# A change to a kernel

A Trainium2 kernel in Tile. Each change is traced through the code before it is run; then its result is given, and at the end why.

## The inputs

From the reference program:

~~~python
D_MODEL = 1024
BATCH = 1
SEQ = 4096
DEPTH = 1
MIX_WIDTH = D_MODEL
A_WIDTH = MIX_WIDTH // 2
A_HEADS = 4
A_HEAD_DIM = A_WIDTH // A_HEADS
CHUNK = 128
CONV_K = 5
B_WIDTH = MIX_WIDTH - A_WIDTH
B_HEAD_DIM = 64
B_Q_HEADS = B_WIDTH // B_HEAD_DIM
B_KV_HEADS = 2
Q_PER_KV = B_Q_HEADS // B_KV_HEADS
WINDOW = 128
BLOCK = 128
N_BUCKETS = 32
MAX_DISTANCE = 128
EPS = 1e-6
NEG_INF = -1e30
IN_COLS = (2 * A_WIDTH + A_WIDTH + A_WIDTH + A_WIDTH + 4 * A_HEADS
           + B_WIDTH + 2 * B_KV_HEADS * B_HEAD_DIM + B_WIDTH)
kernel_name = 'hybrid_mlstm_swa_parallel_heads'
_drawn_inputs = setup_inputs
def setup_inputs(seed: int = 0) -> dict:
    key = jax.random.key(seed)
    ks = jax.random.split(key, 12)
    f32 = jnp.float32
    x = jax.random.normal(ks[0], (BATCH, SEQ, D_MODEL), f32)
    norm_w = 1.0 + 0.02 * jax.random.normal(ks[1], (DEPTH, D_MODEL), f32)
    w_in = jax.random.normal(ks[2], (DEPTH, D_MODEL, IN_COLS), f32) * (D_MODEL ** -0.5)
    conv_w = jax.random.normal(ks[3], (DEPTH, CONV_K, 2 * A_WIDTH), f32) * (CONV_K ** -0.5)
    conv_b = 0.02 * jax.random.normal(ks[4], (DEPTH, 2 * A_WIDTH), f32)
    ig_b = 0.1 * jax.random.normal(ks[5], (DEPTH, 2 * A_HEADS), f32)
    fg_b = (jnp.tile(jnp.linspace(3.0, 6.0, A_HEADS, dtype=f32), 2)[None, :]
            + 0.1 * jax.random.normal(ks[6], (DEPTH, 2 * A_HEADS), f32))
    gate_b = jnp.concatenate([ig_b, fg_b], axis=-1)
    mhn_w = 1.0 + 0.02 * jax.random.normal(ks[7], (DEPTH, A_WIDTH), f32)
    sink = 0.5 * jax.random.normal(ks[8], (DEPTH, B_Q_HEADS), f32)
    rel_bias = 0.5 * jax.random.normal(ks[9], (N_BUCKETS, B_Q_HEADS), f32)
    w_out = jax.random.normal(ks[10], (DEPTH, MIX_WIDTH, D_MODEL), f32) * (MIX_WIDTH ** -0.5)
    final_norm_w = 1.0 + 0.02 * jax.random.normal(ks[11], (D_MODEL,), f32)
    return {'x': x, 'norm_w': norm_w, 'w_in': w_in, 'conv_w': conv_w, 'conv_b': conv_b,
            'gate_b': gate_b, 'mhn_w': mhn_w, 'sink': sink, 'rel_bias': rel_bias,
            'w_out': w_out, 'final_norm_w': final_norm_w}
def setup_inputs(seed=0):
    import zlib
    import numpy as np
    out = dict(_drawn_inputs(seed))
    spreads = {}
    factors = {'norm_w': 3.337,
     'conv_b': 46.183,
     'mhn_w': 23.536,
     'sink': 64.0,
     'rel_bias': 3.081,
     'final_norm_w': 8.004}
    for name, (base, spread) in spreads.items():
        noise = np.random.default_rng([zlib.crc32(name.encode()), seed]).standard_normal(out[name].shape)
        drawn = base * np.exp(spread * noise) if base else spread * noise
        out[name] = jnp.asarray(drawn.astype(out[name].dtype))
    for name, factor in factors.items():
        out[name] = (out[name] * factor).astype(out[name].dtype)
    return out
~~~

## The kernel

This version passes the check below. Parts that the changes do not touch are left out, as marked.

~~~python
import math
from contextlib import ExitStack
import numpy as np
import concourse.bass as bass
import concourse.tile as tile
from concourse import mybir
from concourse.masks import make_identity
F32 = mybir.dt.float32
F32R = mybir.dt.float32r
BF16 = mybir.dt.bfloat16
AF = mybir.ActivationFunctionType
ALU = mybir.AluOpType
PSUM = bass.MemoryType.PSUM
DRAM = bass.MemoryType.DRAM
S = 4096
D = 1024
KT = 8
NH = 4
NCH = 32
EPS = 1e-6
BIG = 1e30
EV = 400
BUCKET_STARTS = [0, 1, 2, 3, 4, 5, 6, 7, 8, 12, 16, 23, 32, 46, 64, 91]
def f32(ap):
    return ap.bitcast(F32)
class Ctx:
    pass
def setup(nc, tc, A, es):
    c = Ctx()
    c.nc, c.tc, c.A, c.es = nc, tc, A, es
    c.cp = es.enter_context(tc.tile_pool(name="const", bufs=1))
    c.wp = es.enter_context(tc.tile_pool(name="wgt", bufs=12))
# ... lines 33 to 39 stand in the diff
    def psum(nb):
        if c.psum_es is not None:
            c.psum_es.close()
        c.psum_es = ExitStack()
        c.nb = nb
        pp.append(c.psum_es.enter_context(tc.tile_pool(name=f"psum{len(pp)}", bufs=1, space=PSUM, reuse_waits="tile")))
    c.psum = psum
    psum(nb)
    c.xT_d = dp.tile([KT // 2, 128, 4, S], F32, name="xT_d")
    c.at_d = dp.tile([NCH, 128, 512], F32, name="at_d")
    c.bv_d = dp.tile([8, 32, 512], F32, name="bv_d")
    c.m_d = dp.tile([2, NCH, NH, 128], F32, name="m_d")
    c.w_d = dp.tile([2, NCH, NH, 128], F32, name="w_d")
    c.q_d = dp.tile([NCH, 128, 512], F32, name="q_d")
    c.k_d = dp.tile([NCH, 128, 512], F32, name="k_d")
    c.kf_d = dp.tile([NCH, 128, 516], F32, name="kf_d")
    c.v_d = dp.tile([NCH, 128, 516], F32, name="v_d")
    c.cb_d = dp.tile([NCH, 128, 516], F32, name="cb_d")
    c.rs_d = dp.tile([16, 256], F32, name="rs_d")
    c.r_d = dp.tile([NCH, 2, 4, 128], F32, name="r_d")
    c.bt_d = dp.tile([4, 128, 2, 512], F32, name="bt_d")
    c.y_d = dp.tile([NCH, 128, KT, 128], F32, name="y_d")
    c.xo_d = dp.tile([NCH // 2, 2, 128, 4, 256], F32, name="xo_d")
    c.x0_d = dp.tile([2, 2, 128, 4, 256], F32, name="x0_d")
    c.wt_d = dp.tile([7, 2, 128, 2, 2, 512], F32, name="wt_d")
    c.ident = c.cp.tile([128, 128], F32, name="ident")
    make_identity(nc, c.ident)
    c.nw = c.cp.tile([128, KT], F32, name="nw")
    c.nhalf = c.cp.tile([128, 4], F32, name="nhalf")
    nc.gpsimd.memset(c.nhalf, -0.5)
    c.gbias = c.wp.tile([128, 512 + 4 * 320], F32, tag="w8", name="G")
    G = c.gbias[:, 0:512].rearrange("p (a b h n) -> p a b h n", a=2, b=2, h=NH)
    c.GI, c.GF = G[:, 0], G[:, 1]
    c.R = c.cp.tile([128, NCH, 2, 4], F32, name="R")
    c.dup = c.cp.tile([128, 4, 2, 128], F32R, tag="td", name="dup")
    return c
def xtile(c, shape, dt, name):
    return c.xp.tile(shape, dt, tag="x4", name=name)
def wtile(c, shape, name):
    return c.wp.tile(shape, F32R, tag="w8", name=name)
def stage(c, src, nk, ncol, name):
    st = xtile(c, [128, nk, ncol], F32, name)
    c.nc.sync.dma_start(st, src)
    return st
def load_split(c, dst_h, dst_l, src, k0, nk, ncol, name, scales=None, st=None):
    nc = c.nc
    st = stage(c, src, nk, ncol, name) if st is None else st
    for k in range(nk):
        s = (c.nw if scales is None else scales)[:, k0 + k:k0 + k + 1]
        nc.scalar.activation(dst_h[:, k, :], st[:, k, :], AF.Copy, scale=s)
        nc.vector.scalar_tensor_tensor(dst_l[:, k, :], st[:, k, :], s, f32(dst_h[:, k, :]),
                                       ALU.mult, ALU.subtract)
def win_src(c, k0, nk, c0, ncol):
    return c.A["w_in"][k0 * 128:(k0 + nk) * 128, c0:c0 + ncol].rearrange("(k p) n -> p k n", p=128)
def behind(c, ins):
    return c.tc.issue_after(ins.ins) if ins is not None else ExitStack()
def cost(w, f):
    f.cost = w
    return f
def interleave(fill, pieces):
    cum = np.cumsum([0.0] + [getattr(f, "cost", 1.0) for f in fill])
    done = 0
    for i, p in enumerate(pieces):
        while done < len(fill) and cum[done + 1] <= cum[-1] * i / len(pieces) + 1e-6:
            fill[done]()
            done += 1
        p()
    for f in fill[done:]:
        f()
def place(fill, pieces):
    cum = np.cumsum([0.0] + [getattr(f, "cost", 1.0) for f in fill])
    done = 0
    for at, p in sorted(pieces, key=lambda z: z[0]):
        while done < len(fill) and cum[done + 1] <= cum[-1] * at + 1e-6:
            fill[done]()
            done += 1
        p()
    for f in fill[done:]:
        f()
def three_k(nc, out, ops, first, last):
# ... lines 120 to 126 left out
def pass1(c):
    nc, tc, A = c.nc, c.tc, c.A
    NB = 16
    with ExitStack() as es:
# ... lines 131 to 196 left out
        def norm_rows(b, after=None):
# ... lines 198 to 210 left out
        def spread(b):
# ... lines 212 to 214 left out
            if b == 3:
                ps = c.ps("b", [128, 256], "rsp")
                for i in range(2):
                    nc.tensor.matmul(ps[:, i * 128:i * 128 + 128], RS3[0][:, i:i + 1].broadcast_to([128, 128]), c.ident,
                                     start=True, stop=True)
                LAST["rsb"] = nc.scalar.copy(RSB[b], ps)
# ... lines 221 to 285 left out
        def bias_tables():
            bps = c.ps("c", [128, 512], "bps")
# ... lines 288 to 304 left out
        KK, Q, V, XT, ST = {}, {}, {}, {}, {}
        def att_a(sl, g):
# ... lines 307 to 314 left out
            lo, hi = max(jl, 64 * half), min(jr, 320 + 64 * half)
            if g == 0:
                ST[sl] = []
            ps = ST[sl]
            ng, rs = c.NG[:, kv, n, :], c.R[:, n, kv, :]
            sp = c.ps("a", [128, 384], f"sp{sl}_{g}")
            qt = qb[kv * 2 + m][:, qc // 64 + half].rearrange("p z q -> p (z q)")
            for z in range(2):
                nc.tensor.matmul(sp[:, lo:hi], qt, kk[:, kv, z, col - 128 + lo:col - 128 + hi],
                                 start=(z == 0), stop=(z == 1))
            s = SB[(2 * sl + m) % 6][:, 256 * half + lo:256 * half + hi]
            nc.vector.tensor_tensor_reduce(out=s, in0=sp[:, lo:hi],
                                           in1=bias[0][:, kv * 2 + m, lo - 64 * half:hi - 64 * half],
                                           op0=ALU.add, op1=ALU.min, scale=-1.0,
                                           scalar=nsink[:, kv, half, m:m + 1], accum_out=ng[:, g:g + 1])
            ps.append(s)
            if g < 3:
                return
            for g in range(4):
                LAST["act"] = nc.scalar.activation(ps[g], ps[g], AF.Exp, scale=-1.0, bias=ng[:, g:g + 1],
                                                   accum_out=rs[:, g:g + 1])
        def sinks():
            for kv in range(2):
# ... lines 338 to 341 left out
                nc.vector.tensor_add(c.R[:, :, kv, :], c.R[:, :, kv, :], ng)
# ... lines 343 to 350 left out
        def att_t(sl, i):
            n = sl // 2
            ends = ((n > 0) * (0,) + (n < NCH - 1) * (1,))
            tp = c.ps("b", [128, 512], f"tp{sl}_{i}")
# ... lines 355 to 372 left out
        def att_o(sl, i):
            n, kv = sl // 2, sl % 2
            ends = ((n > 0) * (0,) + (n < NCH - 1) * (1,))
            if i == 0:
                OP[sl] = c.ps("c", [128, 512], f"op{sl}")
# ... lines 378 to 417 left out
        def transposes(b):
            xs = [x_in[2 * b], x_in[2 * b + 1]]
            XT[b] = []
            def unit(kk):
                tp = c.ps("pj", [128, 2, 256], f"xtp{b}_{kk}")
# ... lines 423 to 435 left out
        def kproj(b):
            R = {}
            def unit(k, j):
                if k == 0 and j == 0:
                    R["x"] = views(b)
                    R["p"] = c.ps("pj", [128, 256], f"kp{b}")
                (xh, xl), kp = R["x"], R["p"]
# ... lines 443 to 462 left out
        def vproj(b):
            R = {}
            def unit(i, k):
                n = 2 * b + i
                if k == 0:
                    R["x"] = views(b)
                    R[i] = c.ps("pj", [128, 2, 144], f"vp{n}")
                (xh, xl), vp = R["x"], R[i]
# ... lines 471 to 494 left out
        def qproj(b):
            R = {}
            Q[b] = []
            def unit(m, k, j):
                if k == 0 and j == 0:
                    R["x"] = views(b)
                    R[m] = c.ps("pj", [128, 256], f"qp{b}_{m}")
                (xh, xl), qp = R["x"], R[m]
# ... lines 503 to 538 left out
        def v2_units(ns):
            c.v2, T, R = {}, {}, {}
            def unit(n, k, j):
                if k == 0 and j == 0:
                    R[n] = c.ps("pj", [128, 512], f"v2p{n}")
# ... lines 544 to 548 left out
                nc.tensor.matmul(R[n], a, c.w2[0][k // 2][:, k % 2, m, :], start=(k == 0 and j == 0),
# ... lines 550 to 553 left out
                nc.scalar.copy(t[:, :, 0:128], R[n].rearrange("p (h d) -> p h d", h=NH))
# ... lines 555 to 683 left out
def gate2(c, wk):
    nc, tri = c.nc, c.tri
    gp = c.ps("b", [128, 4, 128], "gp")
# ... lines 687 to 701 left out
def gate3(c, wk):
    nc = c.nc
    cl, cm, a, b = c.g
    rp = c.ps("b", [1, 4, 128], "rp")
# ... lines 706 to 724 left out
def rnorm(c):
    nc = c.nc
    with behind(c, c.abv):
        nc.vector.reciprocal(c.R, c.R)
    tp = c.ps("b", [128, 2, 128], "rtp")
    for i in range(2):
        nc.tensor.transpose(tp[:, i, :], c.R[:, 16 * i:16 * i + 16].rearrange("p n a g -> p (n a g)"), c.ident)
# ... lines 732 to 735 left out
def gate4(c):
    nc = c.nc
    cl, cm, a, b, ml, dec, one = c.g
    mp = c.ps("b", [128, 4], "mp")
# ... lines 740 to 742 left out
    dp = c.ps("b", [128, 256], "dp")
# ... lines 744 to 763 left out
def gate5(c):
    nc = c.nc
    a, gt = c.g
    for i in (1, 0, 3):
        tp = c.ps("b", [128, 2, 128], f"tm{i}")
# ... lines 769 to 777 left out
def load_xt(c, b, off, name, k):
    nc = c.nc
    t0 = b * 512
    lo = max(t0 - off, 0)
    z = lo - (t0 - off)
# ... lines 783 to 785 left out
    nc.sync.dma_start(f32(t[:, :, z:]), c.xT_d[k // 2, :, 2 * (k % 2):2 * (k % 2) + 2, lo:t0 + 512])
# ... lines 787 to 791 left out
def pass2(c):
    nc, tc, A = c.nc, c.tc, c.A
    with ExitStack() as es:
# ... lines 795 to 809 left out
        nc.gpsimd.memset(C0, 0.0)
        CB, HL, XB = {NCH - 1: C0}, {}, {}
        c.late = {}
        VS, KTS, WV, KF, US = dict(c.v2), {}, {}, {}, {}
        def xv(b, k, lo, hi):
            if b < 7:
                return XB[b][k][:, 0, lo:hi], XB[b][k][:, 1, lo:hi]
            i, lo, hi = (14, lo, hi) if hi <= 258 else (15, lo - 256, hi - 256)
            t = c.x7[i][k // 2][:, k % 2]
            return t[:, 0, lo:hi], t[:, 1, lo:hi]
        def sunit(i):
            T = {}
            def load():
                T["u"] = xtile(c, [128, 4, 256], F32, f"u{i}")
                nc.gpsimd.dma_start(T["u"], c.xo_d[0, i])
            def sums():
                T["h"] = xtile(c, [128, 4, 256], F32R, f"uh{i}")
                nc.scalar.copy(T["h"], T["u"])
            def low():
                nc.gpsimd.dma_start(c.x0_d[i, 0], f32(T["h"]))
                nc.vector.tensor_tensor(out=T["u"].bitcast(F32R), in0=T["u"], in1=f32(T["h"]), op=ALU.subtract)
            return load, sums, low, lambda: nc.gpsimd.dma_start(c.x0_d[i, 1], T["u"])
        def wunit(z):
            t, g = divmod(z, 4)
            T = {}
            def store(x, a):
                nc.gpsimd.dma_start(c.wt_d[:, t // 2, :, t % 2, a, g * 128:g * 128 + 128].rearrange("i p f -> p i f"), x)
            def load():
                u = T["u"] = xtile(c, [128, 8, 128], F32, f"wu{t}_{g}")
                for k, sl in ((t, slice(0, 8, 7)), (t + 4, slice(4, 6))):
                    src = A["w_in"][k * 128:k * 128 + 128, 1536:2560].rearrange("p (e f) -> p e f", e=2)
                    nc.gpsimd.dma_start(u[:, sl, :], src[:, :, g * 128:g * 128 + 128])
            def sums():
                u = T["u"]
                for k, sl in ((t, slice(0, 8, 7)), (t + 4, slice(4, 6))):
                    nc.scalar.activation(u[:, sl, :], u[:, sl, :], AF.Copy, scale=c.nw[:, k:k + 1])
                nc.vector.tensor_sub(u[:, 2], u[:, 7], u[:, 0])
                nc.vector.tensor_sub(u[:, 1], u[:, 5], u[:, 2])
                nc.vector.tensor_sub(u[:, 3], u[:, 5], u[:, 7])
                nc.vector.tensor_sub(u[:, 6], u[:, 4], u[:, 1])
                h = T["h"] = xtile(c, [128, 7, 128], F32R, f"wh{t}_{g}")
                nc.scalar.copy(h, u[:, 0:7])
            def low():
                u, h = T["u"], T["h"]
                store(f32(h), 0)
                nc.vector.tensor_tensor(out=u[:, 0:7].bitcast(F32R), in0=u[:, 0:7], in1=f32(h), op=ALU.subtract)
            return load, sums, low, lambda: store(T["u"][:, 0:7], 1)
        def punit(b):
            T = {}
            def load():
                T["x"] = [xtile(c, [128, 4, 256], F32, f"xs{b}_{h}") for h in range(2)]
                T["r"] = xtile(c, [128, 256], F32, f"rs{b}")
                for h in range(2):
                    nc.gpsimd.dma_start(T["x"][h], A["xt"][b, :, 4 * h:4 * h + 4, :])
                nc.gpsimd.dma_start(T["r"], c.rs_d[b].partition_broadcast(128))
            def scale():
                for x in T["x"]:
                    nc.vector.tensor_tensor(out=x, in0=x, in1=T["r"].unsqueeze(1).broadcast_to([128, 4, 256]), op=ALU.mult)
            def store():
                for h in range(2):
                    nc.gpsimd.dma_start(c.xo_d[b, h], T["x"][h])
            return load, scale, lambda: block_sums(nc.vector, T["x"]), store
        UNITS = [lambda z=z: wunit(z) for z in range(16)]
        for b in range(3):
            UNITS.insert(4 * b, lambda b=b: punit(b))
        UNITS[12:12] = [lambda i=i: sunit(i) for i in range(2)]
        SIDE = {}
        def side(b):
            if not 0 < b < 7:
                return
            if b not in SIDE:
                SIDE[b] = [0, [UNITS.pop(0)() for _ in range(4 if b > 3 else 3)]]
            t = SIDE[b][0]
            SIDE[b][0] += 1
            for z, u in enumerate(SIDE[b][1]):
                for d, f in zip((0, 3, 4, 5), u):
                    if ((0, 0, 4, 6) if b > 3 else (0, 0, 3))[z] + d == t:
                        with behind(c, c.kfs):
                            f()
        def vproj(n):
# ... lines 890 to 896 stand in the diff
                nc.tensor.matmul(vp, a, wv[k // 2][:, k % 2, m, :], start=(k == 0 and j == 0),
                                 stop=(k == KT - 1 and j == 2))
                if k < KT - 1 or j < 2:
                    return
                vt = c.slot([128, NH, 129], F32, f"v2_{n}")
                nc.gpsimd.memset(vt[:, :, 128:129], 1.0)
                nc.scalar.copy(vt[:, :, 0:128], vp.rearrange("p (h d) -> p h d", h=NH))
                nc.sync.dma_start(c.v_d[n], vt.rearrange("p h d -> p (h d)"))
                VS[n] = vt
            return [(lambda k=k, j=j: unit(k, j)) for k in range(KT) for j in range(3)]
        def qkproj(b, m):
            w = wk_ if m >= 4 else wq
            h = m % 4
            cs = slice(h * 128, h * 128 + 128)
            parts = ((0, 258), (258, 514)) if b == 7 else ((0, 512),)
            R = {}
            def unit(lo, hi, k, j):
# ... lines 914 to 920 stand in the diff
                nc.tensor.matmul(up[:, 0:hi - lo], w[k // 2][:, k % 2, a, cs], x, start=(k == 0 and j == 0),
                                 stop=(k == KT - 1 and j == 2))
                if k < KT - 1 or j < 2:
                    return
                nc.scalar.copy(U[:, lo:hi], up[:, 0:hi - lo])
                if hi != parts[-1][1]:
                    return
                if m == 4 and b:
                    HL[b] = wk.tile([128, 8, 4], F32, tag="hl", bufs=2, name=f"hl{b}")
                if b == 7:
                    nc.gpsimd.memset(U[:, 514:516], 0.0)
                else:
                    nc.gpsimd.tensor_copy(U[:, 512:516], HL[b + 1][:, m, :])
                if b:
                    nc.gpsimd.tensor_copy(HL[b][:, m, :], U[:, 0:4])
                cm = (h + 4) if m >= 4 else h
                acc = c.slot([128, 512], F32, f"qk{b}_{m}")
                c.ucopy = nc.scalar.activation(acc, U[:, 0:512], AF.Identity, bias=cb[:, cm:cm + 1], scale=cw[:, cm, 0:1])
                for t in range(1, 5):
                    nc.vector.scalar_tensor_tensor(acc, U[:, t:t + 512], cw[:, cm, t:t + 1], acc, ALU.mult, ALU.add)
                def finish():
                    th = c.slot([128, 512], F32, f"th{b}_{m}")
                    c.qth = nc.scalar.activation(th, acc, AF.Tanh)
                    nc.vector.scalar_tensor_tensor(acc, th, 1.0, acc, ALU.add, ALU.mult)
                    dst = c.k_d if m >= 4 else c.q_d
                    q = nc.gpsimd if b == 7 and m < 4 else nc.sync
                    q.dma_start(dst[4 * b:4 * b + 4, :, h * 128:h * 128 + 128].rearrange("n p t -> p n t"),
                                      acc.rearrange("p (n t) -> p n t", n=4))
                    if m >= 4:
                        KTS[b, h] = acc
                if m > 3 or m in (0, 3) and b:
                    c.late[m] = finish
                else:
                    finish()
            return [[[(lambda z=z: unit(*z)) for z in [(lo, hi, k, j) for j in range(3)]] for k in range(KT)]
                    for lo, hi in parts]
        def flat(parts):
            return [u for p in parts for k in p for u in k]
        def last_two(b):
            p2, p3 = qkproj(b, 2), qkproj(b, 3)
            out = flat(p2[:-1]) + flat(p3[:-1])
            for k in range(KT):
                out += p2[-1][k] + p3[-1][k]
                out.append(cost(0.0, lambda k=k: XB.setdefault(b - 1, []).append(load_xt(c, b - 1, 2, "xb", k))))
            return out
        def last_three():
            ps = [qkproj(7, m) for m in (1, 2, 3)]
            xb = lambda k: cost(0.0, lambda: XB.setdefault(6, []).append(load_xt(c, 6, 2, "xb", k)))
            out = [u for p in ps for u in flat(p[:-1])]
            out += [xb(k) for k in range(4)]
            for k in range(KT):
                out += [u for p in ps for u in p[-1][k]]
                if k % 2:
                    out.append(xb(4 + k // 2))
            return out
        def ktp(b, h):
            acc = KTS[b, h]
            tp = c.ps("b", [128, 4, 128], f"ktp{b}_{h}")
            for i in range(4):
                nc.tensor.transpose(tp[:, i, :], acc[:, i * 128:i * 128 + 128], c.ident)
            kt = [c.slot([128, 4, 128], F32R, f"kt{b}_{h}_{z}") for z in range(2)]
            c.kta = nc.scalar.copy(kt[0], tp)
            c.ktv = nc.vector.tensor_sub(kt[1], tp, f32(kt[0]))
            KTS[b, h] = kt
        def weigh(n):
            wh = xtile(c, [128, NH, 2, 129], F32R, f"wvh{n}")
            wl = xtile(c, [128, NH, 2, 129], F32R, f"wvl{n}")
            raw = xtile(c, [128, NH, 2, 129], F32, f"wvr{n}")
            for d in range(2):
                cc = n if d == 0 else NCH - 1 - n
                wcol = c.TM[:, 1, d, :].rearrange("p (h n) -> p h n", h=NH)[:, :, cc:cc + 1]
                (nc.gpsimd if d == 0 else nc.vector).tensor_tensor(
                    out=raw[:, :, d, :], in0=VS[n], in1=wcol.broadcast_to([128, NH, 129]), op=ALU.mult)
            nc.scalar.copy(wh, raw)
            nc.vector.tensor_sub(wl, raw, f32(wh))
            WV[n] = wh, wl
        def kvmm(n, hh):
            b, i = n // 4, n % 4
            C = CB[n]
            if hh == 0:
# ... lines 1001 to 1010 left out
            kv = c.ps("ab"[hh % 2], [128, 2, 129], f"kv{n}_{hh}")
# ... lines 1012 to 1138 left out
def gate_stream(c):
# ... lines 1140 to 1158 left out
    def pair(j):
# ... lines 1160 to 1194 left out
        def mm(i, k, a):
            if k == 0 and a == 0:
                P[i] = c.ps("pj", [128, 512], f"P{j}_{i}")
# ... lines 1198 to 1232 left out
def zunits(c, tiles, b, pairs=True):
# ... lines 1234 to 1236 left out
    R, nxt = {}, []
    def unit(pr, k, i):
        if k == 0:
            R[i] = c.ps("pk" if b and pr else "pj", [128, 512], f"zbp{b}_{2 * pr + i}")
        ps = R[i]
        g = 2 * pr + i
        w = wb[k // 2][:, k % 2, :, g * 128:g * 128 + 128]
        three_k(nc, ps, (w[:, 0, :], w[:, 1, :], xT[k][:, 0, :], xT[k][:, 1, :]), k == 0, k == KT - 1)
# ... lines 1245 to 1249 left out
        t, at = tiles(f"{b}_{g}")
        nc.sync.dma_start(at, c.at_d[4 * b:4 * b + 4, :, g * 128:g * 128 + 128].rearrange("n p t -> p n t"))
        tv = t.rearrange("p n t -> p (n t)")
        nc.scalar.activation(tv, ps, AF.Tanh, scale=0.5)
        nc.vector.scalar_tensor_tensor(tv, tv, 1.0, ps, ALU.add, ALU.mult)
# ... lines 1255 to 1261 left out
def pass3(c):
    nc, tc, A = c.nc, c.tc, c.A
    with ExitStack() as es:
        wk = c.p23
        c.psum({"pj": 3, "n": 2, "c": 1})
# ... lines 1267 to 1288 left out
        def scores(n):
            L = Ls[n]
            e = L["e"]
            sp = c.ps("c", [128, NH, 128], f"S{n}")
# ... lines 1293 to 1306 left out
        def heads(n, h):
            L, C = Ls[n], Ls[n]["cc"]
            i = h % 2
            if i == 0:
                NUM[n, h // 2] = c.ps("n", [128, 2, 512], f"num{n}_{h}")
# ... lines 1312 to 1346 left out
        def yout(n):
            hs = HS.pop(n)
            yp = c.ps("pj", [128, NH, 128], f"yp{n}")
# ... lines 1350 to 1442 left out
class OutPair:
# ... lines 1444 to 1498 left out
    def product(self, i, mid=None):
# ... lines 1500 to 1502 left out
        for lo, hi in ((0, 256), (256, 512)) if split else ((0, 512),):
            p = self.b[lo] = c.ps("pk" if i in (1, 3, 6) else "pj", [128, 512], f"o{i}_{j}_{lo}")[:, 0:hi - lo]
            for k in range(4):
                for z, m in ((1, 0), (0, 1), (0, 0)):
                    nc.tensor.matmul(p, a[:, z, k, :], w[k // 2][:, k % 2, m, lo:hi],
# ... lines 1508 to 1511 left out
    def evict(self, i, split):
# ... lines 1513 to 1519 left out
        if self.xl:
# ... lines 1521 to 1538 left out
            else:
                for lo in (0, 256):
                    self.dve = nc.vector.tensor_add(x21[:, lo:lo + 256], b[lo], x21[:, lo:lo + 256])
                    if lo == 0:
# ... lines 1543 to 1560 left out
def tail(c):
    nc, tc, A = c.nc, c.tc, c.A
    c.psum({"pk": 3, "pj": 5})
# ... lines 1564 to 1636 left out
        after = OutPair(c, wk, 1)
# ... lines 1638 to 1718 left out
~~~

## The check

Each version is built for the chip and then run in the instruction-level simulator with its race detector on. The run must end, and the outputs must be finite and agree with the reference within bounds. A version can fail by a data race, a semaphore race, a deadlock, NaN or inf, wrong values, a read of memory that it has not written, or a refusal by the build. The simulator fills memory that was never written with NaN and refuses most reads of bytes that still belong to an earlier tile. Tile gives a tile its slot at its first write; tiles of one tag take their slots in the order in which the code first writes them, while other ready work may be reordered; a deadlock over slots is found when the kernel is built. The race detector takes semaphore waits and drains, with what follows from them, as order. Queue order serves between TensorE's matmuls and transposes, except in the row-tile case below; on another engine it does not order a compute instruction's write after an earlier compute instruction's read, whatever the distance. It also counts as data races, when nothing orders them, two engines on one PSUM bank and 32-partition quadrant, reads included; two matmuls from different row tiles of one tiling mode into one bank and quadrant; and two Pool instructions in which different Q7 cores both read or both write the same 16 partitions, the cores being counted from each operand's start partition. A wait on an engine's compute instruction covers its earlier compute instructions. Most reads of SBUF or PSUM bytes last written under another tensor's name are refused, padding included.

## Change 1, to the kernel above

~~~diff
--- before.py
+++ after.py
@@ -33,7 +33,7 @@
     c.xp = es.enter_context(tc.tile_pool(name="xbuf", bufs=14))
     dp = es.enter_context(tc.tile_pool(name="dram", bufs=1, space=DRAM))
     pp = []
-    nb = {"pj": 3, "a": 2, "b": 2, "c": 1}
+    nb = {"pj": 2, "a": 2, "b": 2, "c": 2}
     c.ps = lambda tag, shape, name: pp[-1].tile(shape, F32, tag=tag, bufs=c.nb[tag], name=name)
     c.nb = nb
     c.psum_es = None
@@ -890,7 +890,7 @@
             b, i = n // 4, n % 4
             def unit(k, j):
                 if k == 0 and j == 0:
-                    US["v", n] = c.ps("pj", [128, 512], f"v2p{n}")
+                    US["v", n] = c.ps("c" if n % 2 else "pj", [128, 512], f"v2p{n}")
                 vp = US["v", n]
                 h, l = xv(b, k, 2 + i * 128, 130 + i * 128)
                 a, m = ((l, 0), (h, 1), (h, 0))[j]
@@ -914,7 +914,7 @@
                 if lo == 0 and k == 0 and j == 0:
                     R["U"] = c.slot([128, 516], F32, f"U{b}_{m}")
                 if k == 0 and j == 0:
-                    R["p"] = c.ps("pj", [128, 512], f"up{b}_{m}_{lo}")
+                    R["p"] = c.ps("c" if m == 3 else "pj", [128, 512], f"up{b}_{m}_{lo}")
                 up, U = R["p"], R["U"]
                 xh, xl = xv(b, k, lo, hi)
                 a, x = ((1, xh), (0, xl), (0, xh))[j]
~~~

### Trace

1. Hunk by hunk.
 - Hunk 1: `nb` goes from pj 3, a 2, b 2, c 1 to pj 2, a 2, b 2, c 2. It touches the first PSUM pool, opened by `psum(nb)`.
 - Hunk 2: in pass 2, the `v2p{n}` accumulator moves to tag "c" for odd n.
 - Hunk 3: in pass 2, the `up{b}_{m}_{lo}` accumulator moves to tag "c" for m == 3.

2. Space, hunk 1. Each tile is padded to one bank. Before: 3+2+2+1 = 8. After: 2+2+2+2 = 8. PSUM has 8 banks of 2 KiB per partition, so the pool exactly fills it. A [128, 512] F32 tile is 2048 bytes, one bank. There is no refusal for space.

3. Does tag "c" exist in the pool when pass 2 runs? `c.ps` uses `pp[-1]` and `c.nb[tag]`. The printed `c.psum(...)` calls are in pass 3 and in the tail. Pass 2's lines 795 to 809 are left out. On the printed lines, pass 2 still has the first pool, whose dict has "c". Pass 3's dict is separate and keeps pj 3.

4. Do three accumulators open together still fit? `last_three` takes m = 1, 2, 3 at b = 7 with parts (0,258) and (258,514).
 - First parts: `flat(p[:-1])` runs them one after another. m=1 takes pj slot 0 and is read by `nc.scalar.copy(U[:, lo:hi], ...)`; m=2 takes pj slot 1; m=3 takes c.
 - Second parts: `for k in range(KT)` interleaves the three, so three accumulators stay open from k = 0 to k = 7. m=1 and m=2 occupy both pj slots and m=3 occupies one of two c slots.
 Each earlier occupant has its copy earlier in the code, so no slot waits for a later instruction. Had m=3 stayed on pj, its first matmul would need a slot released only by the copy of m=1, which lies after more of TensorE's work; hunk 3 avoids that.

5. `last_two(b)` interleaves m=2 and m=3 over `parts = ((0, 512),)`. m=2 holds one pj, m=3 one c. One pj is free, the same margin as before (3 minus 2). One c is free.

6. `vproj(n)` in pass 2, block 6: n=24 on pj, 25 on c, 26 on pj, 27 on c; last block: n=0 on pj, 1 on c, 2 on pj, 3 on c. Within one n, 24 units run k = 0..7, j = 0..2 and the last one reads `vp`. If one odd v tile is open beside m=3, that is two c tiles, and there are two slots.

7. Pass 1 with pj reduced to 2. `kproj` holds one `kp`, `qproj` opens `R[m]` at k == 0 and j == 0, `vproj` opens `R[i]` at k == 0, and `v2_units` opens `R[n]`. Do any three stay open at once? The unit lists are left out. A pair of `R[i]`, i below 2, would still fit. `gate_stream` opens `P[i]` in a function named `pair`; its loops and its pool are left out too. This stays an open possibility of a slot cycle, not shown by a printed line.

8. Pass 1 with c raised to 2: `bps` and `op{sl}` already lived with one slot in order. A second slot only lets the next `op` start earlier. Its bank is different, so TensorE writing one and a reader of the other do not meet in a bank.

9. Does a c bank carry stale bits or data from `op` into `v2p` or `up`? The first matmul has `start=(k == 0 and j == 0)`. The Trainium skill's PSUM page says such a matmul clears the written-bits of the whole bank on the quadrants written, then overwrites. Its output spans columns 0 to `hi - lo`, and the copy reads exactly `up[:, 0:hi - lo]`, 258, 256 or 512 columns; `v2p` reads 512, all written. No byte of another name is read.

10. Is reuse ordered? The next tile in a slot waits for the previous tile's accessors through Tile's release, the ScalarE copy among them. That also covers any row-tiled predecessor in pass 1, since its reader comes between. ScalarE reading one c slot while TensorE fills the other uses two banks, so there is no collision.

11. Operands: ScalarE reads PSUM in both copies, as it may; no GpSimd instruction gets a PSUM operand. The scheduling may shift, but SBUF slots for `U` and `vt` are still first written in code order.

12. Weighing: no printed line yields a race, stale read or wrong value. The only real risk is a third open pj tile in unseen pass 1 or `gate_stream` loops, which would be a build-time deadlock. The riskiest new access is m=3's accumulation in c beside m=1 and m=2 in pj; it closes with the count of 2 plus 1 slots in step 4. The forecast is a pass.

Verdict before the run: it passes the check (chance of passing: 80 in 100).

### Result

The version passed the check.

## Why change 1 passed

A near version deadlocked:

~~~text
DeadlockException: Deadlock detected!
Tile up7_3_258_8847 (needed by I-8848, InstMatmult from kernel.py::921) is waiting for a slot of tag 'pj' of pool 'psum0' (bufs=2); all of that tag's slots are held by up7_1_258_8839, up7_2_258_8843.
Tile wvr28_8879 (needed by I-8880, InstTensorTensor from kernel.py::992) is waiting for a slot of tag 'x4' of pool 'xbuf' (bufs=14); all of that tag's slots are held by v2t29_7987, wvh29_8802, wvh30_8738, wvl29_8803, wvl30_8739, xT15_0_6784, xT15_1_6811, xT15_2_6843, xT15_3_6885, xb6_0_8825, xb6_1_8827, xb6_2_8829, xb6_3_8831, xb6_4_8873.
If the tiles on a line above must be live at the same time, raise bufs= for their tag or give some of them another tag.
[cut]
~~~

From that version to this one:

~~~diff
--- before.py
+++ after.py
@@ -891,5 +891,5 @@
             def unit(k, j):
                 if k == 0 and j == 0:
-                    US["v", n] = c.ps("pj", [128, 512], f"v2p{n}")
+                    US["v", n] = c.ps("c" if n % 2 else "pj", [128, 512], f"v2p{n}")
                 vp = US["v", n]
                 h, l = xv(b, k, 2 + i * 128, 130 + i * 128)
@@ -915,5 +915,5 @@
                     R["U"] = c.slot([128, 516], F32, f"U{b}_{m}")
                 if k == 0 and j == 0:
-                    R["p"] = c.ps("pj", [128, 512], f"up{b}_{m}_{lo}")
+                    R["p"] = c.ps("c" if m == 3 else "pj", [128, 512], f"up{b}_{m}_{lo}")
                 up, U = R["p"], R["U"]
                 xh, xl = xv(b, k, lo, hi)
~~~

The easiest place to break is `last_three()`. Its loop `out += [u for p in ps for u in p[-1][k]]` interleaves the second parts (258 to 514) of m = 1, 2 and 3, so three accumulators are open from k = 0 until k = 7. Each is released only after its `nc.scalar.copy(U[:, lo:hi], up[:, 0:hi - lo])`, which runs at the last k. Tag "pj" now has 2 slots. The line that keeps it right is `c.ps("c" if m == 3 else "pj", ...)`: m = 1 and m = 2 fill both "pj" slots and m = 3 takes a slot of "c".

The near version had every `up` on "pj". Its message names this case: `up7_3_258_8847` waits for "pj" of `psum0` (bufs=2), held by `up7_1_258_8839` and `up7_2_258_8843`. The matmuls that finish those two come later in the code than m = 3's first, I-8848. That TensorE kept this order is likely, but the message does not say so. The second line, `wvr28` waiting for one of 14 held "x4" slots, is likely a consequence.

The rule, that a tile waits for a free slot of its tag and that a cycle is found at build, comes from the stated check and the message. Before the change, 3 "pj" slots held all three.

On a chip. No chip run of this version is shown, and a pass in the simulator leaves that open.

The trace in hindsight. The forecast was right. Step 4 decided it: 2 "pj" plus 1 "c" for the three interleaved accumulators, and it foresaw the near version's fault exactly. Step 3 took the pool of pass 2 from printed calls with some lines left out; the message's `psum0` (bufs=2) confirms it for the `up` tiles. Step 7 left open whether unseen pass 1 or `gate_stream` loops hold a third "pj" tile; the pass settles that no slot cycle arises at build. Step 6's two-open count for "c" rests on an unseen piece order; the pass shows only that no slot cycle arises there. Step 10 leans on Tile's release, and the pass agrees.

To carry over. When a tag's slot count is cut, find the loop that interleaves several accumulators and count those open before the first is evacuated; where TensorE keeps the written order, each needs its own slot in the tag it is given.
